# A change to a kernel

A Trainium2 kernel in raw Bass. Each change is traced through the code before it is run; then its result is given, and at the end why.

## The inputs

From the reference program:

~~~python
D_MODEL = 1024
BATCH = 1
SEQ = 2048
DEPTH = 1
EXPAND = 2
D_MIX = EXPAND * D_MODEL
D_CONV = D_MIX // 2
D_GMLP = D_MIX - D_CONV
CONV_GROUPS = 8
CONV_GROUP_DIM = D_CONV // CONV_GROUPS
GMLP_HEADS = 8
GMLP_HEAD_DIM = D_GMLP // GMLP_HEADS
CONV_WIDTH = 31
CONV_HALF = CONV_WIDTH // 2
CHUNK = 128
EPS = 1e-6
D_IN = 3 * D_CONV + 3 * D_GMLP
SPLITS = (D_CONV, 2 * D_CONV, 3 * D_CONV, 3 * D_CONV + D_GMLP, 3 * D_CONV + 2 * D_GMLP)
_first_inputs = first_inputs
_narrow_inputs = first_inputs
D_MIX_2 = D_MODEL
HYENA_WIDTH = D_MIX_2 // 2
POOL_WIDTH = D_MIX_2 - HYENA_WIDTH
HYENA_ORDER = 2
N_DIRECTIONS = 2
SHORT_CONV = 3
FILTER_EMB = 33
FILTER_BANDS = (FILTER_EMB - 1) // 2
FILTER_HIDDEN = 64
FAST_DECAY_PCT = 0.3
SLOW_DECAY_PCT = 1.5
DECAY_TARGET = 1e-2
POOL_WINDOWS = (2, 4, 8, 16)
POOL_GROUP = POOL_WIDTH // len(POOL_WINDOWS)
HYENA_IN = (HYENA_ORDER + 1) * HYENA_WIDTH
PROJ_WIDTH = HYENA_IN + HYENA_WIDTH + 2 * POOL_WIDTH
GRID_W = 64
ATT_HEADS = 8
def setup_inputs(seed=0):
    out = dict(first_inputs(seed))
    for name, value in second_inputs(seed + 1).items():
        if name != "x":
            out[name + "_2"] = value
    for name, value in third_inputs(seed + 2).items():
        if name != "x":
            out[name + "_3"] = value
    return out
def setup_inputs(seed=0):
    import zlib
    import numpy as np
    out = dict(_drawn_inputs(seed))
    spreads = {}
    factors = {'b_out_3': 8.0}
    for name, (base, spread) in spreads.items():
        noise = np.random.default_rng([zlib.crc32(name.encode()), seed]).standard_normal(out[name].shape)
        drawn = base * np.exp(spread * noise) if base else spread * noise
        out[name] = __import__('jax').numpy.asarray(drawn.astype(out[name].dtype))
    for name, factor in factors.items():
        out[name] = (out[name] * factor).astype(out[name].dtype)
    return out
~~~

## The kernel

This version passes the check below. Parts that the changes do not touch are left out, as marked.

~~~python
import math
from contextlib import ExitStack
import numpy as np
import concourse.bass as bass
from concourse import mybir
F32 = mybir.dt.float32
F32R = mybir.dt.float32r
ACT = mybir.ActivationFunctionType
ALU = mybir.AluOpType
AXX = mybir.AxisListType.X
S_LEN = 2048
D = 1024
EPS = 1e-6
TWO_PI = 2 * math.pi
# ... lines 15 to 17 left out
class Sig:
    def __init__(self, c, sem, step, n):
        self.c, self.sem, self.step, self.n, self.at = c, sem, step, n, {}
    def up(self, ev):
        self.n[0] += self.step
        if self.c.counting:
            assert ev not in self.at, ev
            self.at[ev] = self.n[0]
        assert self.at[ev] == self.n[0], ev
        return self.sem, self.step
# ... lines 28 to 31 left out
    def end(self):
        return self.sem, max(self.at.values(), default=0)
class Count:
    def wait_ge(self, sem, value):
        return self
    def then_inc(self, sem, value):
        return self
# ... lines 39 to 47 left out
        self.bank, self.before = {}, {}
# ... lines 49 to 53 left out
        self.before[key] = self.held.get(b)
# ... lines 55 to 59 left out
def make_context(nc, ctx, A):
# ... lines 61 to 70 left out
    def dsig(name, on=None):
        return sig(name, on, 16)
    c.sig, c.dsig = sig, dsig
    c.NF = 52688
    c.pair = ctx.enter_context(nc.sbuf_tensor("pair", [128, 2, 128], mybir.dt.int32))
# ... lines 76 to 85 left out
    def view(name, off, *dims, r=False):
        n = 1
        for d in dims:
            n *= d
        assert off + n <= c.NF, (name, off, dims)
        v = nc.alloc_sbuf_tensor_at(name, [128, n], F32R if r else F32, offset=base + 4 * off, align_bytes=4)[:, :]
        if len(dims) == 2:
            return v.rearrange("p (a b) -> p a b", b=dims[1])
        if len(dims) == 3:
            return v.rearrange("p (a b c) -> p a b c", b=dims[1], c=dims[2])
        return v
    c.view = view
# ... lines 98 to 103 left out
    c.R0 = 1330
# ... lines 105 to 110 left out
    c.Y = nc.dram_tensor("y_tiles", (16, 128, S_LEN), F32, kind="Internal").ap()
    c.GD = nc.dram_tensor("g_tiles", (24, 128, S_LEN), F32, kind="Internal").ap()
    c.const_ld, c.const_ms = dsig("const_ld"), sig("const_ms")
    c.by_act, c.by_dve = sig("bank_read_by_act"), sig("bank_read_by_dve")
# ... lines 115 to 120 left out
    c.row_ld = [dsig(f"row_ld{i}") for i in range(8)]
# ... lines 122 to 124 left out
def take_bank(e, c, key, banks=None):
    banks = banks or c.banks
    p = banks.take(key)
    before = banks.before[key]
    if before is not None:
        e.wait_ge(*emptied(c, before))
    return p
# ... lines 132 to 137 left out
        self.raw = c.view(f"wraw_{blk}", off, 2, 1024)
# ... lines 139 to 150 left out
        dram, col = self.tiles[n]
# ... lines 152 to 175 left out
        tb, j = i // 4, (i % 4) * 128
# ... lines 177 to 184 left out
def out_half(e, c, p, KT, yh, yl, WO, h, before=None):
    for k in range(KT):
        if before is not None:
            before(k)
        wh, wl = WO[:, k, h * 512:(h + 1) * 512], WO[:, k, 1024 + h * 512:1024 + (h + 1) * 512]
        e.matmul(p[:, :], yh(k), wh, start=k == 0, stop=False)
        e.matmul(p[:, :], yh(k), wl, start=False, stop=False)
        t = e.matmul(p[:, :], yl(k), wh, start=False, stop=k == KT - 1)
    return t
# ... lines 194 to 260 left out
    L = S_LEN
# ... lines 262 to 268 left out
    tb = np.stack([2048 - n - 32 * i for n in range(32)])
# ... lines 270 to 286 left out
def window_constants():
# ... lines 288 to 297 left out
    pair = np.stack([same & (s <= t), same & (s >= t)]).astype(np.int32)
# ... lines 299 to 317 left out
    def col(name):
        t, a, n = cols[name]
        return c.pcol[:, t, a:a + n]
# ... lines 321 to 323 left out
    c.cols, c.col, c.convw = cols, col, convw
def b1_layout(c):
    L = c.b1 = K()
    R0, R2, view, take = c.R0, c.R2, c.view, c.take
    param_cols(c)
    L.ss, L.rstd = view("b1_ss", take(16), 16), view("b1_rstd", take(16), 16)
    L.ms, L.cs = view("b1_ms", take(16), 16), view("b1_cs", take(8), 8)
    L.rows = [view(f"b1_x{i}", R0 + 3 * 8192 + i * 1024, 1024) for i in range(8)] + \
             [view(f"b1_x{8 + i}", R2 + 10240 + i * 1024, 1024) for i in range(8)]
    L.wa = view("w_ada", R0, 6, 8, 512)
# ... lines 334 to 336 left out
    L.W = Stream(c, 1, R2, 4, tiles, lambda n: 2 if n > 40 and n % 2 else 1)
    L.srow = view("ada_row", R2 + 2048, 2048)
    L.grow, L.brow = view("gate_row_sb", R2 + 4096, 1024), view("gate_bias", R2 + 5120, 1024)
    L.tmp = view("ht_tmp", R2 + 6144, 4, 512)
    L.junk = view("b1_junk", R2 + 6144, 1024)
    L.praw = view("par_raw", R2 + 8192, 4, 128)
    o = R2 + 10240
    L.AP = [view("conv_in0", o, 2080), view("conv_in1", o + 2080, 2080)]
    L.CV = view("conv_acc", o + 4160, 2048)
    L.sgt = view("b1_sig", o + 6208, 2, 512)
    L.ost = view("b1_ost", o + 7232, 2, 512)
    L.bst = view("v_stats", take(384), 16, 24)
    L.mv, L.rs = view("v_mv", take(32), 16, 2), view("v_rs", take(16), 16)
    L.s2 = view("x1_ss", take(32), 2, 16)
    L.WO = view("wo1", R0, 16, 2048, r=True)
    L.woraw = view("wo1_raw", R2 + 12288, 4, 1024)
    L.LD = view("o1_ld", R2, 4, 1024)
    L.fg, L.gate = view("final_g", R2 + 4096, 1024), view("gate_b", R2 + 5120, 1024)
    L.BT, L.wsT = view("sg_bias", R2 + 6144, 8, 128), view("w_s_t", R2 + 7168, 8, 128)
    p = [R2 + 8192, R2 + 12288]
    L.yh = [view(f"o1_yh{q}", p[q], 2, 1024, r=True) for q in range(2)]
    L.yl = [view(f"o1_yl{q}", p[q] + 2048, 2, 1024, r=True) for q in range(2)]
    L.sq = [view(f"o1_sq{q}", p[q] + 1024, 1024) for q in range(2)]
    L.red = [view(f"o1_red{q}", p[q] + 3072, 256) for q in range(2)]
    L.mu = [view(f"o1_mu{q}", p[q] + 3328, 128) for q in range(2)]
    L.rsd = [view(f"o1_rsd{q}", p[q] + 3456, 128) for q in range(2)]
    L.X, L.T = view("o1_x", R2 + 16384, 1024), view("o1_t", R2 + 17408, 1024)
    L.GR = c.nc.dram_tensor("gate_row", (1024,), F32, kind="Internal").ap()
    L.VR = c.nc.dram_tensor("v_rows", (S_LEN, D), F32, kind="Internal").ap()
    L.slots, n = [], 0
    for ch in range(8):
        L.slots += [("w", n), ("w", n + 1)]
        for tb in range(4):
# ... lines 370 to 374 left out
        for tb in range(4):
# ... lines 376 to 381 left out
    L.conv, jobs = {}, []
    for at, s in enumerate(L.slots):
        many = {"glu": 4, "a": 4, "gate": 4, "bg": 2, "u": 2, "v": 6, "conv": 62}.get(s[0], 0)
        L.conv[at], jobs = jobs[:many], jobs[many:]
        if s[0] == "conv":
            jobs = [(s[1], h, j) for h in range(2) for j in range(31)]
    L.conv_rest = jobs
    L.ostr, L.sgr, L.sg_user = {}, {}, {}
# ... lines 390 to 397 left out
    L.ost_at = {n: s for s, n in L.ostr.items()}
    sig, dsig = c.sig, c.dsig
    L.par_zero, L.par_ld, L.par_tr = sig("par_zero"), dsig("par_ld"), sig("par_turned")
    L.x_ld = [dsig(f"x_ld{q}") for q in range(4)]
    L.ost_out = [dsig(f"b1_out{q}", L.x_ld[q]) for q in range(2)]
    L.wa_ld = [dsig(f"w_ada_ld{q}") for q in range(2)]
    L.brow_ld = dsig("gate_bias_ld")
    L.stat, L.scaled = sig("b1_row_stats"), sig("b1_rows_scaled")
    L.ada, L.ms_done = sig("ada_done"), sig("ada_shift_scale")
    L.gate_st = dsig("gate_row_st")
    L.pads = sig("conv_pads")
    L.conv_step = sig("conv_step")
    L.cv_out = [dsig(f"conv_out{h}") for h in range(2)]
    L.bn = sig("v_stats_done")
    L.wo_ld = [dsig(f"wo_ld{r}") for r in range(4)]
    L.wo_hi, L.wo_lo_dve, L.wo_lo_pool = sig("wo_hi"), sig("wo_lo_dve"), sig("wo_lo_pool")
    c.wo_ld, c.wo_hi, c.wo_lo_dve, c.wo_lo_pool = L.wo_ld, L.wo_hi, L.wo_lo_dve, L.wo_lo_pool
    L.mv_done, L.o_ld, L.c_ld = sig("v_mean_var"), [dsig(f"o1_ld{q}") for q in range(4)], dsig("o1_const_ld")
    L.o_act, L.o_dve, L.o_pool, L.o_pe = sig("o1_act"), sig("o1_dve"), sig("o1_pool"), sig("o1_pe")
    L.xin, L.x1_st = dsig("o1_x_ld"), dsig("x1_st")
def b1_sp(e, c):
    L, A = c.b1, c.A
# ... lines 420 to 453 left out
    L = c.b1
# ... lines 455 to 458 left out
    L = c.b1
# ... lines 460 to 481 left out
    L = c.b1
# ... lines 483 to 485 left out
    L, A, col = c.b1, c.A, c.col
# ... lines 487 to 504 left out
        e.activation(L.junk, L.rows[i], ACT.Square, accum_out=L.ss[:, i:i + 1]).then_inc(*L.stat.up(("sq", i)))
# ... lines 506 to 510 left out
    for tb in range(4):
# ... lines 512 to 532 left out
        elif s[0] in ("glu", "bg"):
# ... lines 534 to 541 left out
        elif s[0] in ("gate", "v"):
# ... lines 543 to 568 left out
def b1_ost_free(e, c, r):
    L = c.b1
    if r >= 2:
        e.wait_ge(*L.ost_out[r % 2][1, r - 2])
        before = L.ost_at[r - 2]
# ... lines 574 to 576 left out
    L = c.b1
# ... lines 578 to 580 left out
    L, A = c.b1, c.A
# ... lines 582 to 629 left out
        e.activation(L.T, L.X, ACT.Square, accum_out=s).then_inc(*L.o_act.up(("xsq", i)))
# ... lines 631 to 634 left out
        e.activation(L.T, L.X, ACT.Square, accum_out=L.s2[:, 1, i:i + 1]).then_inc(*L.o_act.up(("x1sq", i)))
# ... lines 636 to 638 left out
    L, col = c.b1, c.col
# ... lines 640 to 655 left out
    for tb in range(4):
# ... lines 657 to 718 left out
    L = c.b1
# ... lines 720 to 722 left out
    L = c.b1
# ... lines 724 to 760 left out
        e.scalar_tensor_tensor(rsd, p[:, 128:256], 1.0 / D, rsd, ALU.mult, ALU.subtract).then_inc(*c.by_dve.up(("st", i)))
# ... lines 762 to 799 left out
    L = c.b1
    for tb in range(4):
# ... lines 802 to 835 left out
def b1_pe(e, c):
    L = c.b1
# ... lines 838 to 856 left out
    for tb in range(4):
# ... lines 858 to 910 left out
    for i in range(16):
        q = i % 2
        def before(k):
            if k == 0:
                e.wait_ge(*L.o_dve["l0", i])
            if k == 8:
                e.wait_ge(*L.o_pool["l1", i])
            if i == 0:
                e.wait_ge(*(L.wo_lo_pool if k % 2 else L.wo_lo_dve)[1, k])
# ... lines 920 to 933 left out
    for tb in range(4):
# ... lines 935 to 941 left out
def b2_layout(c):
    L = c.b2 = K()
    R0, R2, view, sig, dsig = c.R0, c.R2, c.view, c.sig, c.dsig
# ... lines 945 to 947 left out
    L.W = Stream(c, 2, R2, 3, [(w_in, q * 128) for q in cols], lambda n: 1)
    o = R2 + 8192
    L.rows = view("b2_rows", o, 8, 1024)
    L.B = [view(f"b2_b{i}", o + 2064 * i, 2064) for i in range(4)]
    L.ost = view("b2_ost", o + 8256, 4, 512)
    L.ec = view("edge_counts", o + 10304, 4, 16)
    L.pw = view("pool_w", c.take(512), 4, 128)
    L.slots = []
# ... lines 956 to 977 left out
    L.ostr = {}
# ... lines 979 to 981 left out
    B = c.b1
# ... lines 983 to 1093 left out
def b2_dve(e, c):
# ... lines 1095 to 1109 left out
    for s in L.slots:
        if s[0] == "pool":
# ... lines 1112 to 1122 left out
            cur, nxt, lo, hi, d = L.B[2], L.B[3], 1, 2063, 1
            for m in range(g):
# ... lines 1125 to 1127 left out
                cur, nxt, lo, hi, d = nxt, cur, lo + d, hi - d, 2 * d
# ... lines 1129 to 1210 left out
def hy_layout(c):
# ... lines 1212 to 1233 left out
    B = c.b1
# ... lines 1235 to 1416 left out
def hy_dve(e, c):
# ... lines 1418 to 1422 left out
    hi = float(np.float32(6.28125))
    mid = float(np.float32(TWO_PI - 6.28125))
    lo = float(np.float32(TWO_PI - 6.28125 - float(np.float32(TWO_PI - 6.28125))))
# ... lines 1426 to 1696 left out
def o2_pool(e, c):
# ... lines 1698 to 1720 left out
    for i in range(16):
# ... lines 1722 to 1725 left out
        X = L.X[:, i % 2, :]
# ... lines 1727 to 1729 left out
def o2_pe(e, c):
# ... lines 1731 to 1747 left out
    for i in range(16):
        q = i % 2
        def before(k):
            if k == 0:
                e.wait_ge(*L.yl_done[i])
            if i == 0:
                e.wait_ge(*(c.wo_lo_pool if k % 2 else c.wo_lo_dve)[2, k])
        for h in range(2):
            p = take_bank(e, c, ("out", 2, i, h))
            out_half(e, c, p, 8, lambda k: L.yh[q][:, k * 128:(k + 1) * 128], lambda k: L.yl[q][:, k * 128:(k + 1) * 128],
                     L.WO, h, before if h == 0 else None).then_inc(*L.o_pe.up((i, h)))
# ... lines 1759 to 1765 left out
def b3_layout(c):
    L = c.b3 = K()
    view, sig, dsig, R0 = c.view, c.sig, c.dsig, c.R0
# ... lines 1769 to 1776 left out
    L.WO, L.WOraw = view("wo3", R0, 8, 2048, r=True), view("wo3_raw", R0, 8, 2048)
    o = al(2048)
    L.rows, L.QC, L.KC = view("x2_rows_sb", o, 2, 1024), view("chain_q", o, 2, 512), view("chain_kv", o + 1024, 2, 512)
    o = at[0]
    L.OST, L.RQ = view("b3_ost", al(1536), 3, 512), view("rec_q", al(512), 512)
# ... lines 1782 to 1788 stand in the diff
    L.QD, L.KD, L.KE, L.QE = (view(f"rec_{n}", al(m * 256), m, 256) for n, m in (("qd", 2), ("kd", 2), ("ke", 2), ("qe", 4)))
    L.K32 = [view(f"rec_k32_{d}", al(512), 2, 256) for d in range(2)]
# ... lines 1791 to 1793 left out
    L.lb, L.SB = view("o3_shift", o + 1024, 1024), view("chain_s", o + 2048, 8, 128)
# ... lines 1795 to 1808 left out
    def dram(name, *shape):
        return c.nc.dram_tensor(name, shape, F32, kind="Internal").ap()
# ... lines 1811 to 1818 left out
    H, B1, B2 = c.hy, c.b1, c.b2
# ... lines 1820 to 1824 left out
    L.pool0 = sig("b3_zeros", B1.pads)
# ... lines 1826 to 1829 left out
    L.qe_st, L.kv_st, L.o_st = [dsig(f"chain_q_st{i}") for i in range(4)], [dsig(f"chain_kv_st{i}") for i in range(2)], [dsig(f"rec_o_st{i}") for i in range(2)]
    L.vis_ld, L.v_ld = [dsig(f"att_ld{i}", H.b_ld[i]) for i in range(2)], [dsig(f"att_v_ld{i}", H.k_ld[i]) for i in range(2)]
    L.sg_ld, L.y_st = [dsig(f"att_gate_ld{i}", H.b_ld[2 + i]) for i in range(2)], [dsig(f"att_y_st{i}", H.dec_ld[i]) for i in range(2)]
    L.a_pe, L.a_act, L.a_dve, L.b_pe, L.b_dve = sig("att_pe"), sig("att_act"), sig("att_dve"), sig("bias_flipped"), sig("bias_masked")
    L.ch_ld, L.fo_ld = [dsig(f"chain_ld{i}", H.a_ld[i]) for i in range(2)], [dsig(f"fin_ld{i}", s) for i, s in enumerate(H.a_ld[2:4] + H.u_ld[0:2])]
# ... lines 1835 to 1841 stand in the diff
    L.tiles, slots, pre, post = [], [], {}, {}
    def before(s, *step):
        pre.setdefault(s, []).append(step)
    def after(s, *step):
        post.setdefault(s, []).append(step)
    def col(kind, i, column):
        L.tiles.append((kind, i, column))
        slots.append([("col", len(L.tiles) - 1, tb, kind, i)])
    def pair(kind, q, column):
        n = len(L.tiles)
        assert n % 2 == 0
# ... lines 1853 to 1886 stand in the diff
        n = units[0][1]
        last[n] = s
# ... lines 1889 to 1891 left out
    for n in range(144):
        u = slots[last[n]][0]
        L.last_unit[n] = u
        if n >= 4:
            after(last[n - 4], "ld", n)
            before(last[n - 4] + 2, "split", n)
    L.begin = [36 * tb for tb in range(4)]
# ... lines 1899 to 1908 stand in the diff
        if d:
            after(e + 2, "qst", n)
            after(e + 4, "kvst", n)
# ... lines 1912 to 1921 stand in the diff
        L.first_step.setdefault(v, m)
        L.last_step[v] = m
    L.avs = [(v, a) for v, (pr, groups, g0, g1) in enumerate(L.visits) for a in groups]
    def att_at(m, s):
        v, a, j = L.steps[m]
        after(s, "qk", m)
        before(s + 1, "div", m)
        after(s + 1, "turn", m)
        after(s + 2, "val", m)
        if j == 0:
            before(s, "sg", L.avs.index((v, a)))
        if j == 3:
            if where.get(m + 1) == s:
                after(s + 2, "att_o", L.avs.index((v, a)))
            else:
                before(s + 3, "att_o", L.avs.index((v, a)))
    for pr in range(4):
        after(5 + 6 * pr, "bias_ld", pr)
# ... lines 1940 to 1989 stand in the diff
            L.order += [("turn_x", 4 * (s // 36) + j) for j in range(4)]
        if s < 144:
            L.order += slots[s]
            if s + 6 in L.begin:
                L.order += [("row_ld", 4 * ((s + 6) // 36) + j) for j in range(2)]
# ... lines 1995 to 2001 stand in the diff
            L.ostr[u] = len(L.ostr)
    L.put_of = {}
# ... lines 2004 to 2007 left out
def levels(L, n):
    tb, hd, d, h_ = L.units[n]
    s, out = n % 2, []
    for B, X in ((128, L.X[0]), (64, L.X[1]), (32, L.X[2])):
# ... lines 2012 to 2030 left out
def b3_sp(e, c):
# ... lines 2032 to 2035 left out
    def ld(n):
# ... lines 2037 to 2041 left out
    def row_ld(i):
# ... lines 2043 to 2060 left out
    def visit(v):
        pr, groups, g0, g1 = L.visits[v]
# ... lines 2063 to 2122 left out
    for s in L.order:
# ... lines 2124 to 2161 left out
        elif k == "ost":
# ... lines 2163 to 2165 left out
            e.dma_start(L.OD[hd][:, 512 * tb:512 * tb + 512], L.O[:, b % 2, :]).then_inc(*L.o_st[b % 2].up(b))
        elif k == "wo":
            if s[1] == 0:
                e.wait_ge(*L.done[L.last_unit[143]])
            if s[1] >= 4:
                e.wait_ge(*L.wo_hi[s[1] - 4])
            e.dma_start(L.WOraw[:, s[1], 1024:2048], A["w_out_3"][0][s[1] * 128:(s[1] + 1) * 128, :]).then_inc(*L.wo_ld[s[1] % 4].up(("wo", s[1])))
        elif k == "ch_ld":
# ... lines 2174 to 2176 left out
            if n < 2:
                for q in range(4):
                    e.wait_ge(*L.qe_st[q].end())
                for q in range(2):
                    e.wait_ge(*L.kv_st[q].end())
                    e.wait_ge(*L.o_st[q].end())
            else:
                e.wait_ge(*L.ch_pe[n - 2])
                e.wait_ge(*L.ch_dve[n - 2, 0])
            e.dma_start(L.QC[:, n % 2, :], L.QED[hd][:, sl]).then_inc(*L.ch_ld[n % 2].up((n, "q")))
            e.dma_start(L.KC[:, n % 2, :], L.KVD[hd][:, sl]).then_inc(*L.ch_ld[n % 2].up((n, "kv")))
        elif k == "fin_ld":
            n = s[1]
            tb, hd = chain_unit(n)
            sl = slice(512 * tb, 512 * tb + 512)
            if n >= 4:
# ... lines 2193 to 2198 stand in the diff
        elif k == "fin2":
            for n in (s[1] - 1, s[1]):
                tb, hd = chain_unit(n)
                e.wait_ge(*L.fin_d[n, 1])
                e.dma_start(c.Y[4 + hd][:, 512 * tb:512 * tb + 512], L.FO[n % 4]).then_inc(*L.ry_st[n % 4].up(n))
        elif k == "o_const":
            e.wait_ge(*L.r_pe[63, "out", 1])
            for q in range(3):
                e.wait_ge(*L.ost_st[q].end())
# ... lines 2208 to 2234 stand in the diff
    L, b_in = c.b3, c.col("b_in_3")
    for s in b2_done(c):
        e.wait_ge(*s)
    def split(n):
        e.wait_ge(*L.w_ld[n % 4][n])
        e.activation(L.W[:, n % 4, 0:1024], L.Wraw[:, n % 4, 1024:2048], ACT.Copy).then_inc(*L.hi.up(n))
# ... lines 2241 to 2247 left out
    def unit(u):
        n, tb, kind, i = u[1:5]
        if kind == "f":
# ... lines 2251 to 2254 left out
            e.activation(L.FG[:, d, :], L.pb[u][:, :], ACT.Sigmoid, bias=b_in[:, 20 + 4 * d + hd:21 + 4 * d + hd]).then_inc(*c.by_act.up(u))
        elif kind in ("rg", "ag"):
# ... lines 2257 to 2260 left out
            e.activation(L.OST[:, r % 3, :], L.pb[u][:, :], ACT.Silu, bias=b_in[:, b:b + 1]).then_inc(*c.by_act.up(u))
# ... lines 2262 to 2285 left out
    for s in L.order:
# ... lines 2287 to 2305 left out
        elif k == "prod":
# ... lines 2307 to 2310 left out
            e.activation(L.AT[:, n % 2, :], L.ra["prod", n][:, 0:256], ACT.Copy).then_inc(*L.r_act.up((n, "at")))
        elif k == "state":
            n = s[1]
            if L.units[n][2]:
# ... lines 2315 to 2317 left out
                e.activation(L.KVS[:, n % 2, :], L.rb["kv", n][:, 256:512], ACT.Copy).then_inc(*c.by_act.up(("kv", n)))
        elif k == "out":
            n = s[1]
            tb, hd, d, h = L.units[n]
            if d and h:
                b = 4 * tb + hd
                e.wait_ge(*L.r_pe[n, "out", 1])
                if b >= 2:
                    e.wait_ge(*L.o_st[b % 2][b - 2])
                e.activation(L.O[:, b % 2, :], L.ob["o", b][:, :], ACT.Copy).then_inc(*c.by_act.up(("o", b)))
        elif k == "qk":
            m = s[1]
            x, st = L.E[:, m % 4, 0:128 * len(step_bias(L, m)[1])], L.st[:, m % 4, :]
            e.wait_ge(*L.a_dve["max", m])
            e.activation(x, x, ACT.Exp, bias=st[:, 0:1], accum_out=st[:, 1:2]).then_inc(*L.a_act.up(("exp", m)))
        elif k == "turn":
            m = s[1]
            w = 128 * len(step_bias(L, m)[1])
            e.wait_ge(*L.a_pe["turn", m])
# ... lines 2337 to 2347 stand in the diff
            if n >= 2:
                e.wait_ge(*L.fin_d[n - 2, 1])
# ... lines 2350 to 2352 left out
        elif k == "fin2":
            for n in (s[1] - 1, s[1]):
                e.wait_ge(*L.fin_p[n])
                e.activation(L.NF[:, n % 2, :], L.fb["fin", n][:, :], ACT.Ln, scale=1.0 / 128, bias=c.eps).then_inc(*c.by_act.up(("fin", n)))
            for n in (s[1] - 1, s[1]):
                e.wait_ge(*c.by_act["fin", n])
# ... lines 2359 to 2366 stand in the diff
            e.wait_ge(*L.o_dve["mv", i])
            e.activation(v, L.sto[:, i % 2, 13:14], ACT.Ln, bias=L.eps5).then_inc(*L.o_act.up((i, 0)))
            e.wait_ge(*L.o_act[i, 0])
            e.activation(v, v, ACT.Exp, scale=-0.5).then_inc(*L.o_act.up((i, 1)))
def before_hd(tb, hd):
    return (tb, hd - 1) if hd else (tb - 1, 3)
def b3_dve(e, c):
# ... lines 2374 to 2378 left out
    for d, nm in enumerate(("lb_fwd_logits_3", "lb_bwd_logits_3")):
        l, a = c.col(nm), 32 * d
        m, e0, e1, lo = (L.lbv[:, a + 4 * i:a + 4 * i + 4] for i in range(4))
        e.tensor_tensor(m, l[:, 0:4], l[:, 4:8], ALU.max).then_inc(*L.bound_d.up((d, "max")))
        e.wait_ge(*L.bound_d[d, "max"])
        e.tensor_tensor(e0, l[:, 0:4], m, ALU.subtract).then_inc(*L.bound_d.up((d, "sub0")))
        e.tensor_tensor(e1, l[:, 4:8], m, ALU.subtract).then_inc(*L.bound_d.up((d, "sub")))
# ... lines 2386 to 2390 left out
        e.tensor_tensor(lo, e0, m, ALU.mult).then_inc(*L.bound_d.up((d, "lo")))
        e.wait_ge(*L.bound_d[d, "lo"])
        e.tensor_scalar(L.lbv[:, a + 16:a + 20], lo, -1.0, 1.0, ALU.mult, ALU.add).then_inc(*L.bound_d.up((d, "span")))
# ... lines 2394 to 2440 left out
    def element(n):
# ... lines 2442 to 2459 left out
        end = v3(bb, 128)[:, :, 127:128].to_broadcast([128, 2, 128])
# ... lines 2461 to 2469 left out
    def state(n):
# ... lines 2471 to 2485 left out
    def bias(pr):
# ... lines 2487 to 2496 left out
    for s in L.order:
# ... lines 2498 to 2534 left out
        elif k == "qk":
# ... lines 2536 to 2538 left out
            x, st = L.E[:, m % 4, 0:128 * len(gs)], L.st[:, m % 4, :]
            e.wait_ge(*L.a_pe["qk", m])
            if m >= 4:
                e.wait_ge(*L.a_pe["turn", m - 4])
            else:
                e.wait_ge(*L.rd_st[0])
            e.scalar_tensor_tensor(x, L.ab["qk", m][:, 0:128 * len(gs)], 64 ** -0.5, L.BT[:, v % 2, bs], ALU.mult, ALU.add).then_inc(*c.by_dve.up(("qk", m)))
            e.wait_ge(*c.by_dve["qk", m])
            e.tensor_reduce(st[:, 0:1], x, AXX, ALU.max, negate=True).then_inc(*L.a_dve.up(("max", m)))
        elif k == "div":
            m = s[1]
            x, st = L.E[:, m % 4, 0:128 * len(step_bias(L, m)[1])], L.st[:, m % 4, :]
            e.wait_ge(*L.a_act["exp", m])
            e.reciprocal(st[:, 2:3], st[:, 1:2]).then_inc(*L.a_dve.up(("rec", m)))
            e.wait_ge(*L.a_dve["rec", m])
            e.tensor_scalar(x, x, st[:, 2:3], None, ALU.mult).then_inc(*L.a_dve.up(("div", m)))
        elif k == "att_o":
            w = s[1]
            v, a = L.avs[w]
            m = L.first_step[v] + 4 * (a - L.visits[v][1][0]) + 3
            e.wait_ge(*L.a_pe["val", m])
            e.wait_ge(*L.sg_ld[w % 2][w])
            if w >= 2:
                e.wait_ge(*L.y_st[w % 2][w - 2])
# ... lines 2563 to 2573 stand in the diff
            chain_state(e, c, n, tb, hd)
        elif k == "ch_o":
            n = s[1]
            e.wait_ge(*L.ch_pe[n])
            e.wait_ge(*L.fo_ld[n % 4][n, "gate"])
            e.tensor_tensor(L.FO[n % 4], L.FO[n % 4], L.cb["chain", n][:, :], ALU.add).then_inc(*c.by_dve.up(("chain", n)))
        elif k == "fin2":
            for n in (s[1] - 1, s[1]):
                hd, yo = n % 4, L.FO[n % 4]
                e.wait_ge(*L.fin_a[n, "rs"])
# ... lines 2584 to 2609 stand in the diff
    return first_of(at // 4, hd) + at % 4 // 2
def chain_state(e, c, n, tb, hd):
    L = c.b3
    e.wait_ge(*L.ch_ld[n % 2][n, "kv"])
    if n == 0:
        e.wait_ge(*L.r_pe[63, "out", 1])
        for q in L.qe_st:
            e.wait_ge(*q.end())
    for m in range(4):
        j, k = 3 - m, 4 * (n // 4) + m
        to, now, kv = chain_slot(L, hd, k + 1), chain_slot(L, hd, k), L.KC[:, n % 2, (3 - m) * 128:(4 - m) * 128]
        if k == 0:
            e.tensor_copy(to, kv).then_inc(*L.ch_dve.up((n, 1)))
        else:
            e.wait_ge(*state_in(L, n, m))
            e.scalar_tensor_tensor(to, now, L.decb[:, 4 * tb + hd, j:j + 1], kv, ALU.mult, ALU.add).then_inc(*L.ch_dve.up((n, (m + 1) % 4)))
# ... lines 2626 to 2630 left out
def b3_pool(e, c):
# ... lines 2632 to 2638 left out
    def split(n):
        e.wait_ge(*L.hi[n])
        e.tensor_tensor(L.W[:, n % 4, 1024:2048], L.Wraw[:, n % 4, 1024:2048], L.W[:, n % 4, 0:1024], ALU.subtract).then_inc(*L.lo.up(n))
    for n in range(4):
        split(n)
    for s in L.order:
# ... lines 2645 to 2647 left out
        elif k == "el":
            n = s[1]
            k = inputs_of(L, n)[1]
            for lv, (B, x, kd, qs, ks) in enumerate(levels(L, n)):
                e.wait_ge(*L.r_act[n, "k", lv])
                e.tensor_tensor(kd[:, :, ks], kd[:, :, ks], v3(k, B)[:, :, ks], ALU.mult).then_inc(*L.r_pool.up((n, lv)))
            for name, t in (("kd", L.KD), ("ke", L.KE)):
# ... lines 2655 to 2677 stand in the diff
        e.wait_ge(*s)
    def turn_x(i):
        for g in range(2):
            p = take_bank(e, c, ("x", i, g), L.pb)
            e.wait_ge(*L.row_ld[i % 2][i])
# ... lines 2683 to 2685 left out
    def unit(u):
        n, tb = u[1:3]
        p = take_bank(e, c, u, L.pb)
        e.wait_ge(*c.by_dve["x", 4 * tb + 3, 1])
        s = n % 4
        if u[0] == "col":
            e.wait_ge(*L.lo[n])
# ... lines 2693 to 2697 left out
        else:
            e.wait_ge(*L.lo[n + 1])
# ... lines 2700 to 2737 left out
    def state(n):
# ... lines 2739 to 2767 left out
    def values(m):
        v, a, j = L.steps[m]
        pr, groups, g0, g1 = L.visits[v]
# ... lines 2771 to 2783 left out
    for s in L.order:
# ... lines 2785 to 2802 left out
        elif k == "qk":
            m = s[1]
            v, a, j = L.steps[m]
            pr, groups, g0, g1 = L.visits[v]
# ... lines 2807 to 2810 left out
            e.matmul(p[:, 0:128 * len(gs)], L.QB[v % 2][:, 4 * (a - groups[0]) + j, :],
                     L.AK[:, v % 2, 4 * (gs[0] - g0):4 * (gs[-1] - g0 + 1), COL0[j]:COL0[j] + 32], start=True, stop=True).then_inc(*L.a_pe.up(("qk", m)))
        elif k == "turn":
# ... lines 2814 to 2818 left out
            t.then_inc(*L.a_pe.up(("turn", m)))
        elif k == "val":
            values(s[1])
        elif k == "chain":
# ... lines 2823 to 2825 left out
            if n == 0:
                e.wait_ge(*c.by_dve["prod", 63])
            e.wait_ge(*L.ch_ld[n % 2][n, "kv"])
# ... lines 2829 to 2835 left out
            t.then_inc(*L.ch_pe.up(n))
        elif k == "fin":
            n = s[1]
            p = take_bank(e, c, ("fin", n), L.fb)
# ... lines 2840 to 2844 left out
        elif k == "o":
            i, h = s[1:]
            def before(k):
# ... lines 2848 to 2856 stand in the diff
def sp_program(e, c):
    b1_sp(e, c)
# ... lines 2859 to 2946 left out
~~~

## The check

Each version is built for the chip and then run in the instruction-level simulator with its race detector on. The run must end, and the outputs must be finite and agree with the reference within bounds. A version can fail by a data race, a semaphore race, a deadlock, NaN or inf, wrong values, a read of memory that it has not written, or a refusal by the build. The simulator fills memory that was never written with NaN and refuses most reads of bytes that still belong to an earlier tile.

## Change 1, to the kernel above

~~~diff
--- before.py
+++ after.py
@@ -1782,7 +1782,8 @@
     L.KK, L.BB, L.WB = view("rec_k", al(1024), 2, 512), view("rec_b", al(1024), 2, 512), view("rec_w", al(512), 512)
     L.FG, L.VH = view("rec_f", al(1024), 2, 512), view("rec_v", al(2048), 4, 512)
     L.reset, L.vb = view("scan_reset", al(512), 512), view("value_bias", al(1024), 2, 512)
-    L.Y2, L.Y2raw = view("o3_y", o, 2, 2048, r=True), view("o3_y_raw", o, 2, 2048)
+    at_y = [o, o + 2048, R0 + 16384]
+    L.Y2, L.Y2raw = [view(f"o3_y{i}", a, 2048, r=True) for i, a in enumerate(at_y)], [view(f"o3_y_raw{i}", a, 2048) for i, a in enumerate(at_y)]
     L.XO, L.bo, L.lg = view("o3_x", o + 4096, 3, 1024), view("o3_bias", o + 7168, 1024), view("o3_gain", o + 8192, 1024)
     o = at[0]
     L.X = [view(f"rec_x{i}", al(512), 2, 256) for i in range(3)]
@@ -1835,7 +1836,7 @@
     L.ry_st = [dsig(f"rec_y_st{i}", s) for i, s in enumerate(H.k_ld[2:4] + [H.g_ld, c.ost_out[3]])]
     L.ch_pe, L.ch_dve, L.fin_a, L.fin_p, L.fin_d = sig("chain_pe"), sig("chain_dve"), sig("fin_act"), sig("fin_pe"), sig("fin_dve")
     L.wo_ld, L.wo_hi, L.wo_lo = [dsig(f"wo3_ld{i}", L.w_ld[i]) for i in range(4)], sig("wo3_hi"), sig("wo3_lo")
-    L.c3_ld, L.y_ld, L.x_ld = dsig("o3_const_ld", B1.wa_ld[1]), [dsig(f"o3_y_ld{i}") for i in range(2)], [dsig(f"o3_x_ld{i}") for i in range(3)]
+    L.c3_ld, L.y_ld, L.x_ld = dsig("o3_const_ld", B1.wa_ld[1]), [dsig(f"o3_y_ld{i}") for i in range(2)] + [dsig("o3_y_ld2", L.row_ld[0])], [dsig(f"o3_x_ld{i}") for i in range(3)]
     L.out_st = [dsig(f"out_st{i}") for i in range(3)]
     L.o_pe, L.o_dve, L.o_act, L.o_pool = sig("o3_pe", B2.o_pe), sig("o3_dve", B2.o_dve), sig("o3_act", B2.o_act), sig("o3_pool", B2.o_pool)
 def b3_order(L):
@@ -1853,34 +1854,47 @@
         L.tiles.extend([(kind, q, column), (kind, q, column + 1)])
         slots.extend([[("row", n, tb, kind, q, 2 * t)] for t in range(2)])
     rq = {}
+    def forget(hd):
+        col("f", (hd, 0), 20 + hd)
+        col("f", (hd, 1), 24 + hd)
+        rq[tb, hd] = len(slots)
+        col("rq", hd, 16 + hd)
+    aq = []
     for tb in range(4):
-        for q in range(2):
-            pair("i", q, 28 + 2 * q)
-        for hd in range(4):
-            col("f", (hd, 0), 20 + hd)
-            col("f", (hd, 1), 24 + hd)
-            rq[tb, hd] = len(slots)
-            col("rq", hd, 16 + hd)
-            if tb < 3:
-                for kind, column in (("rg", 32), ("ag", 12), ("aq", 0), ("ak", 4)):
+        if tb < 3:
+            for hd in range(4):
+                if hd == 0 and tb == 0:
+                    for q in range(2):
+                        pair("i", q, 28 + 2 * q)
+                forget(hd)
+                col("rg", hd, 32 + hd)
+                if hd == 0 and tb:
+                    for q in range(2):
+                        pair("i", q, 28 + 2 * q)
+                for kind, column in (("ag", 12), ("aq", 0), ("ak", 4)):
                     col(kind, hd, column + hd)
-            elif hd < 2:
-                if hd == 0:
-                    col("rg", hd, 32 + hd)
-                pair("v", hd, 8 + 2 * hd)
-                if hd == 1:
-                    col("rg", hd, 32 + hd)
-                col("ak", hd, 4 + hd)
-            else:
-                col("rg", hd, 32 + hd)
-                for kind, i, column in ((("ak", 2, 6), ("ak", 3, 7), ("aq", 0, 0)) if hd == 2 else (("aq", 1, 1), ("aq", 2, 2), ("aq", 3, 3))):
-                    col(kind, i, column)
-        if tb < 3:
             for q in range(2):
                 pair("v", q, 8 + 2 * q)
         else:
             for i in range(4):
-                col("ag", i, 12 + i)
+                col("ak", i, 4 + i)
+            for q in range(2):
+                pair("v", q, 8 + 2 * q)
+            for q in range(2):
+                pair("i", q, 28 + 2 * q)
+            for d in range(2):
+                col("f", (0, d), 20 + 4 * d)
+            for hd in range(4):
+                rq[tb, hd] = len(slots)
+                col("rq", hd, 16 + hd)
+                aq.append(len(slots))
+                col("aq", hd, hd)
+                col("ag", hd, 12 + hd)
+                if hd < 3:
+                    col("f", (hd + 1, 0), 21 + hd)
+                col("rg", hd, 32 + hd)
+                if hd < 3:
+                    col("f", (hd + 1, 1), 25 + hd)
     assert len(slots) == 144 and len(L.tiles) == 144
     last = {}
     for s, units in enumerate(slots):
@@ -1899,10 +1913,10 @@
     L.units = [(tb, hd, d, h) for tb in range(4) for hd in range(4) for d in range(2) for h in range(2)]
     for n, (tb, hd, d, h) in enumerate(L.units):
         r = rq[tb, hd]
-        e = r + (1, 2, 4, 5)[2 * d + h]
+        e = r + ((1, 2, 3, 4) if tb == 3 else (1, 2, 4, 5))[2 * d + h]
         if d == 0 and h == 0:
             before(r, "log", tb, hd)
-        before(e, "el", n)
+        (after if tb == 3 else before)(e, "el", n)
         after(e + 2, "prod", n)
         after(e + 3, "state", n)
         after(e + 4, "out", n)
@@ -1912,10 +1926,10 @@
         if d and h:
             after(e + 5, "ost", n)
     L.visits = []
-    for groups in ([0], [1, 2], [3, 4], [7], [5, 6]):
-        for pr in range(4):
-            g0, g1 = max(groups[0] - 1, 0), min(groups[-1] + 1, 7)
-            L.visits.append((pr, groups, g0, g1))
+    sets = [(pr, groups) for groups in ([0], [1, 2], [3, 4]) for pr in range(4)] + [(pr, groups) for pr in range(4) for groups in ([7], [5, 6])]
+    for pr, groups in sets:
+        g0, g1 = max(groups[0] - 1, 0), min(groups[-1] + 1, 7)
+        L.visits.append((pr, groups, g0, g1))
     L.steps = [(v, a, j) for v, (pr, groups, g0, g1) in enumerate(L.visits) for a in groups for j in range(4)]
     L.first_step, L.last_step = {}, {}
     for m, (v, a, j) in enumerate(L.steps):
@@ -1940,50 +1954,49 @@
         after(9 + 6 * pr, "bias", pr)
         after(11 + 6 * pr, "bias_st", pr)
     where = {}
-    for m, (v, a, j) in enumerate(L.steps):
-        g = v // 4
-        k = m - (0, 16, 48, 80, 96)[g]
-        if g == 0:
-            s = 36 + 3 + 2 * k
-        elif g < 3:
-            s = 36 * (g + 1) + 3 + k
+    for m in range(len(L.steps)):
+        if m < 16:
+            where[m] = 36 + 3 + 2 * m
+        elif m < 48:
+            where[m] = 72 + 3 + m - 16
+        elif m < 80:
+            where[m] = 108 + 3 + (m - 48) // 2
         else:
-            s = 147 + k // 2 if g == 3 else 155 + 2 * k // 3
-        where[m] = s
-    for v in range(len(L.visits)):
-        s = where[L.first_step[v]] - 5
-        if v % 4 == 0:
-            s += 3 if v // 4 < 4 else 0
-        after(max(s, where[L.last_step[v - 2]] + 2 if v >= 2 else 0), "visit", v)
+            where[m] = 128 + (m - 80) // 2
+    for v, (pr, groups, g0, g1) in enumerate(L.visits):
+        ready = (36, 72, 108)[v // 4] if v < 12 else aq[pr] + 1
+        after(max(ready + 1, where[L.first_step[v]] - 6, where[L.last_step[v - 2]] + 2 if v >= 2 else 0), "visit", v)
     for m in range(len(L.steps)):
         att_at(m, where[m])
-    t0 = 144
     for k in range(8):
-        after(t0 + k // 4, "wo", k)
-    for q, tb in enumerate(range(3, -1, -1)):
-        for hd in range(4):
-            n, s = 4 * q + hd, t0 + 1 + 4 * q + hd
-            after(s - 2 if n >= 2 else s, "ch_ld", n)
-            after(s - 2 if n in (2, 3) else s if n < 2 else t0 + 4 * q - 4 + (hd | 1) + 5, "fin_ld", n)
-            after(s + 1, "chain", n)
-            after(s + 2, "ch_o", n)
-            after(s + 3, "fin", n)
-            if n % 2:
-                after(s + 4, "fin2", n)
-    o0 = t0 + 19
-    L.seq = [15, 14] + list(range(9, -1, -1)) + [13, 12, 11, 10]
-    after(o0 - 2, "o_const")
+        after(144 if k < 4 else 148, "wo", k)
+    for k in range(0, 8, 4):
+        before(148 if k < 4 else 152, "wo_split", k)
+    c0 = 150
+    for n in range(16):
+        s = c0 + n
+        after(s - 1 if n >= 2 else c0, "ch_ld", n)
+        after(s + 1 - n % 2 if n >= 4 else c0, "fin_ld", n)
+        after(s + 1, "chain", n)
+        after(s + 2, "ch_o", n)
+        after(s + 3, "fin", n)
+        if n % 2:
+            after(s + 4, "fin2", n)
+    o0 = c0 + 10
+    after(o0 - 3, "o_const")
     for i in range(16):
         s = o0 + 2 * i
         after(s - 4, "y_ld", i)
-        before(s - 2, "y_split", i)
+        before(s - 1, "y_split", i)
+        after(s - 3, "x_ld", i)
         after(s, "o", i, 0)
         after(s + 1, "o", i, 1)
         after(s + 2, "o_end", i)
+        after(s + 3, "o_st", i)
     end = max(max(pre), max(post)) + 1
     L.order = []
     rank = {"split": 0, "log": 1, "div": 2, "el": 3, "sg": 4, "y_split": 5, "att_o": 1.5,
-            "ld": 0, "val": 1, "turn": 2, "qk": 3, "bias": 4, "out": 5, "state": 6, "prod": 7, "chain": 8, "ch_o": 9, "o": 10, "o_end": 11}
+            "ld": 0, "val": 1, "turn": 2, "qk": 3, "bias": 4, "out": 0.3, "state": 0.4, "prod": 0.5, "ch_o": 8, "chain": 9, "o": 10, "o_end": 11, "fin_ld": 22, "y_ld": 23, "o_st": 24, "x_ld": 25, "ch_ld": 26}
     for s in range(end):
         L.order += sorted(pre.get(s, []), key=lambda x: rank.get(x[0], 20))
         if s in L.begin:
@@ -1995,7 +2008,7 @@
             L.order += [("put", u) for u in (slots[s - 1] if s else [])]
         if s == 144:
             L.order += [("put", u) for u in slots[143]]
-        L.order += sorted(post.get(s, []), key=lambda x: rank.get(x[0], 20))
+        L.order += sorted(post.get(s, []), key=lambda x: 30 if x[0] == "el" else rank.get(x[0], 20))
     L.ostr = {}
     for u in L.order:
         if u[0] in ("col", "row") and u[3] in ("aq", "ak", "ag", "rg", "v"):
@@ -2193,6 +2206,8 @@
                 e.wait_ge(*L.ry_st[n % 4][n - 4])
             else:
                 e.wait_ge(*L.r_pe[63, "out", 1])
+                for q in L.o_st:
+                    e.wait_ge(*q.end())
             e.dma_start(L.FO[n % 4], L.OD[hd][:, sl]).then_inc(*L.fo_ld[n % 4].up((n, "o")))
             stored((tb, "rg", hd))
             e.dma_start(L.GF[:, n % 4, :], c.GD[16 + hd][:, sl]).then_inc(*L.fo_ld[n % 4].up((n, "gate")))
@@ -2208,27 +2223,36 @@
             for n, dst in (("b_out_3", L.bo), ("ln_gain_3", L.lg), ("ln_bias_3", L.lb)):
                 e.dma_start(dst, row(A, n).partition_broadcast(128)).then_inc(*L.c3_ld.up(n))
         elif k == "y_ld":
-            i = s[1]
-            if i >= 2:
-                e.wait_ge(*L.o_pe[i - 2, 1])
-            it = L.seq[i]
+            i, it = s[1], 15 - s[1]
+            b = y_buffer(i)
+            if i == 6:
+                e.wait_ge(*L.ch_pe[15])
+                e.wait_ge(*L.ch_dve[15, 0])
+            elif i >= 2:
+                e.wait_ge(*L.o_pe[i - 2 if i < 6 else i - 3, 1])
             if it < 4:
                 for q in L.ry_st:
                     e.wait_ge(*q.end())
+            else:
+                for n in range(12 - 4 * (it // 4), 16 - 4 * (it // 4)):
+                    e.wait_ge(*L.ry_st[n % 4][n])
             for w in att_needed(L, it):
                 e.wait_ge(*L.y_st[w % 2][w])
-            e.dma_start(L.Y2raw[:, i % 2, 1024:2048].rearrange("p (k t) -> p k t", k=8), c.Y[0:8, :, it * 128:(it + 1) * 128].rearrange("k p t -> p k t")) \
-                .then_inc(*L.y_ld[i % 2].up(i))
+            e.dma_start(L.Y2raw[b][:, 1024:2048].rearrange("p (k t) -> p k t", k=8), c.Y[0:8, :, it * 128:(it + 1) * 128].rearrange("k p t -> p k t")) \
+                .then_inc(*L.y_ld[b].up(i))
+        elif k == "x_ld":
+            i, it = s[1], 15 - s[1]
             if i >= 3:
                 e.wait_ge(*L.out_st[i % 3][i - 3])
             e.dma_start(L.XO[:, i % 3, :], c.X2[it * 128:(it + 1) * 128, :]).then_inc(*L.x_ld[i % 3].up(i))
-        elif k == "o_end":
-            i = s[1]
-            e.wait_ge(*L.o_pool["y", i])
-            it = L.seq[i]
+        elif k == "o_st":
+            i, it = s[1], 15 - s[1]
+            e.wait_ge(*L.o_dve["n", i])
             e.dma_start(c.out[it * 128:(it + 1) * 128, :], L.XO[:, i % 3, :]).then_inc(*L.out_st[i % 3].up(i))
     for s in L.out_st:
         e.wait_ge(*s.end())
+def y_buffer(i):
+    return i % 2 if i < 6 else (i - 4) % 3
 def att_needed(L, i):
     return [w for w, (v, a) in enumerate(L.avs) if a == i // 2]
 def b3_act(e, c):
@@ -2337,11 +2361,10 @@
             if m >= 3:
                 e.wait_ge(*L.a_pe["val", m - 3])
             e.activation(L.PT[:, m % 3, 0:w], L.ab["turn", m][:, 0:w], ACT.Copy).then_inc(*c.by_act.up(("turn", m)))
-        elif k == "wo":
-            if s[1] % 4 == 3:
-                for q in range(s[1] - 3, s[1] + 1):
-                    e.wait_ge(*L.wo_ld[q % 4]["wo", q])
-                    e.activation(L.WO[:, q, 0:1024], L.WOraw[:, q, 1024:2048], ACT.Copy).then_inc(*L.wo_hi.up(q))
+        elif k == "wo_split":
+            for q in range(s[1], s[1] + 4):
+                e.wait_ge(*L.wo_ld[q % 4]["wo", q])
+                e.activation(L.WO[:, q, 0:1024], L.WOraw[:, q, 1024:2048], ACT.Copy).then_inc(*L.wo_hi.up(q))
         elif k == "fin":
             n = s[1]
             e.wait_ge(*c.by_dve["chain", n])
@@ -2359,8 +2382,9 @@
                 e.activation(L.NF[:, n % 2, :], L.NF[:, n % 2, :], ACT.Exp, scale=-0.5).then_inc(*L.fin_a.up((n, "rs")))
         elif k == "y_split":
             i = s[1]
-            e.wait_ge(*L.y_ld[i % 2][i])
-            e.activation(L.Y2[:, i % 2, 0:1024], L.Y2raw[:, i % 2, 1024:2048], ACT.Copy).then_inc(*L.o_act.up(("hi", i)))
+            b = y_buffer(i)
+            e.wait_ge(*L.y_ld[b][i])
+            e.activation(L.Y2[b][:, 0:1024], L.Y2raw[b][:, 1024:2048], ACT.Copy).then_inc(*L.o_act.up(("hi", i)))
         elif k == "o_end":
             i = s[1]
             v = L.sto[:, i % 2, 14:15]
@@ -2563,11 +2587,6 @@
             to = "p (r j q) -> p r j q"
             e.tensor_tensor(L.YS[:, w % 2, :].rearrange(to, r=4, j=4), c.P[4][:, 256 * (w % 2):256 * (w % 2) + 256].rearrange("p (j r q) -> p r j q", j=4, r=4),
                             L.SG[:, w % 2, :].rearrange(to, r=4, j=4), ALU.mult).then_inc(*c.by_dve.up(("att_o", w)))
-        elif k == "wo":
-            if s[1] % 4 == 3:
-                for q in range(s[1] - 3, s[1] + 1, 2):
-                    e.wait_ge(*L.wo_hi[q])
-                    e.tensor_tensor(L.WO[:, q, 1024:2048], L.WOraw[:, q, 1024:2048], L.WO[:, q, 0:1024], ALU.subtract).then_inc(*c.wo_lo_dve.up((3, q)))
         elif k == "chain":
             n = s[1]
             tb, hd = 3 - n // 4, n % 4
@@ -2584,26 +2603,34 @@
                 e.scalar_tensor_tensor(yo, yo, gain[:, hd:hd + 1], L.NF[:, n % 2, :], ALU.mult, ALU.mult).then_inc(*L.fin_d.up((n, 0)))
                 e.wait_ge(*L.fin_d[n, 0])
                 e.tensor_tensor(yo, yo, L.GF[:, n % 4, :], ALU.mult).then_inc(*L.fin_d.up((n, 1)))
+        elif k == "o_const":
+            e.wait_ge(*L.c3_ld["ln_bias_3"])
+            e.tensor_scalar(L.bo, L.bo, 2.0 ** -0.25, None, ALU.mult).then_inc(*L.o_dve.up("bias"))
         elif k == "y_split":
             i = s[1]
             e.wait_ge(*L.o_act["hi", i])
-            e.tensor_tensor(L.Y2[:, i % 2, 1024:2048], L.Y2raw[:, i % 2, 1024:2048], L.Y2[:, i % 2, 0:1024], ALU.subtract).then_inc(*L.o_dve.up(("lo", i)))
+            y, raw = L.Y2[y_buffer(i)], L.Y2raw[y_buffer(i)]
+            e.tensor_tensor(y[:, 1024:2048], raw[:, 1024:2048], y[:, 0:1024], ALU.subtract).then_inc(*L.o_dve.up(("lo", i)))
         elif k == "o":
             i, h = s[1:]
             X, sl = L.XO[:, i % 3, :], slice(512 * h, 512 * h + 512)
             e.wait_ge(*L.o_pe[i, h])
-            e.wait_ge(*L.x_ld[i % 3][i])
+            e.wait_ge(*L.o_pool["bias", i])
             e.scalar_tensor_tensor(X[:, sl], X[:, sl], 2.0 ** 0.25, L.pb["out", 3, i, h][:, :], ALU.mult, ALU.add).then_inc(*c.by_dve.up(("out", 3, i, h)))
         elif k == "o_end":
             i = s[1]
             X, st = L.XO[:, i % 3, :], L.sto[:, i % 2, :]
-            e.wait_ge(*L.o_pool["bias", i])
+            e.wait_ge(*c.by_dve["out", 3, i, 1])
             for h in range(2):
                 e.bn_stats(st[:, 6 * h:6 * h + 6], X[:, h * 512:(h + 1) * 512]).then_inc(*L.o_dve.up(("st", i, h)))
             e.wait_ge(*L.o_dve["st", i, 1])
             e.bn_aggr(st[:, 12:14], st[:, 0:12]).then_inc(*L.o_dve.up(("mv", i)))
+            e.wait_ge(*L.o_dve["mv", i])
+            e.wait_ge(*L.c3_ld["ln_bias_3"])
+            e.scalar_tensor_tensor(X, X, st[:, 12:13], L.lg, ALU.subtract, ALU.mult).then_inc(*L.o_dve.up(("c", i)))
+            e.wait_ge(*L.o_dve["c", i])
             e.wait_ge(*L.o_act[i, 1])
-            e.tensor_scalar(X, X, st[:, 12:13], st[:, 14:15], ALU.subtract, ALU.mult).then_inc(*L.o_dve.up(("n", i)))
+            e.scalar_tensor_tensor(X, X, st[:, 14:15], L.lb, ALU.mult, ALU.add).then_inc(*L.o_dve.up(("n", i)))
 def rq_unit(L, tb, hd):
     return next(u for u in L.order if u[0] == "col" and u[2:5] == (tb, "rq", hd))
 def chunk_unit(hd, at):
@@ -2655,23 +2682,16 @@
                 v = t[:, n % 2, :]
                 e.wait_ge(*L.r_act[n, "qd" if name == "kd" else "ke"])
                 e.tensor_tensor(v, v, k, ALU.mult).then_inc(*L.r_pool.up((n, name)))
-        elif k == "wo":
-            if s[1] % 4 == 3:
-                for q in range(s[1] - 2, s[1] + 1, 2):
-                    e.wait_ge(*L.wo_hi[q])
-                    e.tensor_tensor(L.WO[:, q, 1024:2048], L.WOraw[:, q, 1024:2048], L.WO[:, q, 0:1024], ALU.subtract).then_inc(*c.wo_lo_pool.up((3, q)))
-        elif k == "o" and s[2] == 1:
+        elif k == "wo_split":
+            for q in range(s[1], s[1] + 4):
+                e.wait_ge(*L.wo_hi[q])
+                e.tensor_tensor(L.WO[:, q, 1024:2048], L.WOraw[:, q, 1024:2048], L.WO[:, q, 0:1024], ALU.subtract).then_inc(*c.wo_lo_pool.up((3, q)))
+        elif k == "x_ld":
             i = s[1]
-            e.wait_ge(*c.by_dve["out", 3, i, 1])
-            e.wait_ge(*L.c3_ld["ln_bias_3"])
+            e.wait_ge(*L.x_ld[i % 3][i])
+            if i == 0:
+                e.wait_ge(*L.o_dve["bias"])
             e.tensor_tensor(L.XO[:, i % 3, :], L.XO[:, i % 3, :], L.bo, ALU.add).then_inc(*L.o_pool.up(("bias", i)))
-        elif k == "o_end":
-            i = s[1]
-            X = L.XO[:, i % 3, :]
-            e.wait_ge(*L.o_dve["n", i])
-            e.tensor_tensor(X, X, L.lg, ALU.mult).then_inc(*L.o_pool.up(("g", i)))
-            e.wait_ge(*L.o_pool["g", i])
-            e.tensor_tensor(X, X, L.lb, ALU.add).then_inc(*L.o_pool.up(("y", i)))
 def b3_pe(e, c):
     L = c.b3
     for s in b2_done(c):
@@ -2848,9 +2868,9 @@
                 if k == 0:
                     e.wait_ge(*L.o_dve["lo", i])
                 if i == 0:
-                    e.wait_ge(*(c.wo_lo_pool if k % 2 else c.wo_lo_dve)[3, k])
-            p = take_bank(e, c, ("out", 3, i, h), L.pb)
-            out_half(e, c, p, 8, lambda k: L.Y2[:, i % 2, k * 128:(k + 1) * 128], lambda k: L.Y2[:, i % 2, 1024 + k * 128:1024 + (k + 1) * 128],
+                    e.wait_ge(*c.wo_lo_pool[3, k])
+            p, y = take_bank(e, c, ("out", 3, i, h), L.pb), L.Y2[y_buffer(i)]
+            out_half(e, c, p, 8, lambda k: y[:, k * 128:(k + 1) * 128], lambda k: y[:, 1024 + k * 128:1024 + (k + 1) * 128],
                      L.WO, h, before if h == 0 else None).then_inc(*L.o_pe.up((i, h)))
 def value_unit(L, tb, hd, t):
     return next(u for u in L.order if u[0] == "row" and u[2:] == (tb, "i", hd // 2, t))
~~~

### Trace

1. Hunks in order.
 - Layout: `L.Y2`/`L.Y2raw` become three 2048-word views at `o`, `o + 2048` and `R0 + 16384`.
 - Semaphores: `L.y_ld` gains a third, sharing `L.row_ld[0]`.
 - `b3_order`, columns: `forget`, the new place of the "i" pairs, a new tb 3 layout, list `aq`.
 - `b3_order`, units: `e` offsets (1,2,3,4) and `after` for "el" in tb 3.
 - Visits: the last eight run per `pr`, with [7] then [5, 6].
 - Timing: `where`, visit slots, `wo`, new `wo_split`, chain base `c0 = 150`, `o0 = c0 + 10`, new `x_ld` and `o_st`, rank table, "el" last.
 - SP: `fin_ld` waits for `o_st` ends; `y_ld` gets buffer waits and per-chain `ry_st` waits; `x_ld` and `o_st` are split off.
 - ACT: `wo_split`; `y_split` by buffer.
 - DVE: `wo` removed; bias scaled once; the `o_end` normalization is fused with gain and shift.
 - Pool: all of the `wo` subtraction; bias added into XO before the matmul result.
 - PE: waits only on `wo_lo_pool`; operands come from `y_buffer(i)`.

2. Slot count and parity. Tb 0 has 4 + 28 + 4 = 36 slots. Tb 1 and 2 put the "i" pairs at offset 4, which is even, and the "v" pairs at 32. Tb 3 runs ak 108–111, v 112–115, i 116–119, f 120–121, then rq at 122, 128, 134, 140 and aq at 123, 129, 135, 141. It ends with rg at 143. Both `assert n % 2 == 0` and the 144 total hold.

3. Do the values arrive before their use when "i" moves? In tb 1, rq is at 38, so e = 39 and state is post 42; head 0's rows are slots 40 and 41, put by 42. In tb 3 the rows at 116–119 precede e = 123. The previous block's last unit has rq at 36tb + 27, e = +32 and out at +36, ahead of the overwrite at +40. The schedule places each producer first.

4. Visits. v = 12: aq[0] = 123 gives ready + 1 = 125; last_step[10] = 71 sits at slot 122, plus 2 = 124; the result is 125, and the first step m = 80 is at 128. v = 15: last_step[13] = 91 is at 133, so 135, with the first step at 136. v = 19: last_step[17] = 115 is at 145, so 147, with the first step at 148. m = 127 is at 151. Each visit precedes its qk. With two steps a slot, turn m needs val m − 3: in rank order val (1) precedes turn (2), and for m = 2k + 1 the needed val 2k − 2 is in the same slot. This one closes.

5. y buffers. i = 0..5 use 0,1,0,1,0,1; i = 6 uses 2; 7 uses 0 (previous user 4); 8 uses 1 (previous 5); 9 uses 2 (previous 6). `e.wait_ge(*L.o_pe[i - 2 if i < 6 else i - 3, 1])` names exactly those users. Buffer 2 starts just after WO's 8 × 2048 words. The allocator lines there are left out; the i == 6 waits on `ch_pe[15]` and `ch_dve[15, 0]` fit chain_q/chain_kv, and (15, 0) is the m = 3 step, the last one.

6. wo. SP loads k = 0..3 at post 144, and 4..7 at post 148 behind `wo_hi[k - 4]`. ACT makes those in pre 148 and the rest in pre 152. Pool writes all eight `wo_lo_pool`, and PE waits for all eight. No wait is orphaned by the removed DVE block.

7. Chain loop. n = 0 has chain at 151, ch_o at 152, fin at 153. n = 1 has fin2 at 151 + 4 = 155; n = 3 has s = 153 and fin2 at 157. `fin_ld` for 4 and 5 is at 155 with rank 22, after fin2 (20) of the pair 0, 1, so `ry_st[0][0]` is already issued. `ch_ld` 2 at 151 has rank 26, after chain 0 (9). These close.

8. Does the new `y_ld` wait also lie after its stores? For i = 0, `it` = 15 and it // 4 = 3, so the added loop is `range(12 - 12, 16 - 12)`: n = 0, 1, 2, 3, each `e.wait_ge(*L.ry_st[n % 4][n])`. The increments come from SP itself, under "fin2": `e.dma_start(c.Y[4 + hd]...).then_inc(*L.ry_st[n % 4].up(n))`. Entry ("fin2", 3) issues n = 2 and n = 3.
 Slots: `after(s - 4, "y_ld", i)` with s = o0 = 160 puts y_ld 0 in post 156. `after(s + 4, "fin2", n)` with s = c0 + 3 = 153 puts fin2 3 in post 157. L.order is built by ascending s, so rank cannot reverse two different slots. The only fin2 entries before y_ld 0 are n = 1 at 155, covering 0 and 1.

9. Could another instruction satisfy that wait? `ry_st[2]` and `ry_st[3]` reuse semaphores of earlier phases, but the value asked for is the cumulative count recorded for events 2 and 3 by `up`. `Sig.up` adds the step before storing, so the value is reached only with those stores. Both y_ld and fin2 are branches of the one `for s in L.order` in `b3_sp`. SP's sequence thus blocks at the wait for n = 2, and the DMA that would raise it stands behind it in SP's own stream. The Trainium skill page on DMA says the semaphore wait happens on the issuing sequencer before dispatch, so the later DMA cannot be issued ahead of it. This is a self-wait with no way out on any schedule.

10. Middle and last trips of the same wait. i = 4 is at post 164 and needs n = 4..7; fin2 7 is at 161, fine. i = 8 is at 172 and needs 8..11; fin2 11 is at 165. i = 12 is at 180 and uses the ends; fin2 15 is at 169. i = 1 is at 158, after 157. Only i = 0 is out of order, by one slot.

11. Remaining arithmetic. Pool adds bo · 2^(-1/4) to x, then DVE multiplies by 2^(1/4) and adds PSUM, giving x · 2^(1/4) + b + out, as before. The fused `(X − mean) · gain`, then `· rstd + shift`, equals the old result. Each DVE instruction has at most one PSUM input, and Pool touches SBUF only. `x_ld` for i waits for `out_st` of i − 3. `o_st` i − 3 is at post o0 + 2i − 3, the same slot as `x_ld` i, with rank 24 before 25, so it is issued first.

12. Weighing. Slots, buffers, visits, wo and arithmetic close on the printed lines; some bank and overlay lines are left out. The certain fault is step 8: SP waits in slot 156 for stores it issues only in slot 157. The forecast is a hang at the first y_ld, with the remaining engines starved behind it.

Verdict before the run: it deadlocks (chance of passing: 4 in 100).

### Result

The version deadlocked.

~~~text
DeadlockException: Deadlock detected!
simulate(): machine quiescent with 13 timeline(s) still parked — deadlock:
  Core 0: SP waits for an instruction of its own.
  Core 0: SP is stuck at I-27437 (EventSemaphore, just before kernel.py:2241): hy_gate_ld (Sem194) is 128 and must be >= 144. SP I-27446 (DMACopy, kernel.py:2218) would add 16, but comes 7 instructions after this wait, on the same engine; 3 more instructions would add to it.
  Core 0: PL is stuck at I-43365 (EventSemaphore, just before kernel.py:2694): o3_x_ld0 (Sem246) is 0 and must be >= 16. SP I-27464 (DMACopy, kernel.py:2247) would add 16, but comes 18 instructions after I-27437, where SP is
~~~

## Trying a fix

Step 8 found this. `hy_gate_ld` is `ry_st[2]`, the semaphore of n = 2: SP holds at 128, needs 144, and its own DMA comes 7 instructions later. PL's missing `o3_x_ld0` only follows from SP. The first y load has to come after fin2 3; moving it alone leaves the later slots as they are.

~~~diff
--- before.py
+++ after.py
@@ -1987,5 +1987,5 @@
     for i in range(16):
         s = o0 + 2 * i
-        after(s - 4, "y_ld", i)
+        after(s - 4 if i else s - 3, "y_ld", i)
         before(s - 1, "y_split", i)
         after(s - 3, "x_ld", i)
~~~

The y load 0 moves to post 157, where rank 23 puts it behind fin2 3 and o_const at rank 20, still before its split in pre 159. Loads 4, 8 and 12 already follow their stores. No buffer or count changes. Loads 2 to 5 wait for PE work one slot ahead, whose printed inputs are issued earlier. Left-out bank and overlay lines in the denser tail, which the hang kept from running, remain the main risk. Chance of passing: 80 in 100.

The patched version passed the check.

The pass confirms that post 157 frees the wait for n = 2 and 3, and that the tail hides no second fault the check finds; the patched version was not run on a chip. The patch cures the fault: every wait stays. It gives up one slot of lead for load 0 alone. By slots, `c0 = 149` with `o0` held at 160 would also put fin2 3 ahead, in slot 156; that was not tested.

## Why change 1 failed

The rule comes from the code: SP runs its steps in the order of `L.order`, so a store it issues itself has to stand before its wait for that store. Before the change, load 0 had no `ry_st` wait, since that stood under `if it < 4:`, and it lay in slot 159, well behind fin2 3 in 152.

A chip would hang too (not run): the Trainium skill's DMA page has the issuing sequencer perform a semaphore wait before dispatch.

The trace in hindsight. The trace's forecast was right. Steps 8 and 9 decided it and hold: the slots put the wait first, and wait and stores share SP's stream. Step 10 also holds: only i = 0 is early, with i = 4, 8 and 12 at 164, 172 and 180 against fin2 slots 161, 165 and 169. Step 5 rested on left-out allocator lines for the third buffer, and step 12 left some banks and overlays open. The patched version keeps those lines, which settles them for the simulator only.

To carry over. When a change moves a load earlier in a slot-ordered schedule, moves the stores it waits for later, or adds or narrows its wait for particular stores, compute the slot and rank of each awaited store that the same queue issues, and check that it comes before the wait, the first trip above all.
